# A change to a kernel

A Trainium2 kernel in raw Bass. Each change is traced through the code before it is run; then its result is given, and at the end why.

## The inputs

From the reference program:

~~~python
D_MODEL = 1024
BATCH = 1
SEQ = 256
DEPTH = 1
GRID_W = 64
EPS = 1e-6
GLA_HEADS = 4
GLA_DK = 64
GLA_DV = 128
GLA_RANK = 16
GLA_NORMALIZER = 16.0
GLA_CHUNK = 64
ATT_HEADS = 8
ATT_KV_HEADS = 2
ATT_DH = 64
Q_BLOCK = 128
ROPE_THETA = 10000.0
N_EXPERTS = 32
TOP_K = 4
D_FF = D_MODEL
SWIGLU_ALPHA = 1.702
SWIGLU_LIMIT = 7.0
EXPERT_BLOCK = 256
GLA_QK = GLA_HEADS * GLA_DK
GLA_V = GLA_HEADS * GLA_DV
ATT_Q = ATT_HEADS * ATT_DH
ATT_KV = ATT_KV_HEADS * ATT_DH
D_MIX = GLA_V + ATT_Q
IN_SPLITS = (GLA_QK, GLA_QK, GLA_V, GLA_V, GLA_RANK, GLA_RANK, ATT_Q, ATT_KV, ATT_KV)
D_IN = GLA_QK * 2 + GLA_V * 2 + GLA_RANK * 2 + ATT_Q + ATT_KV * 2
kernel_name = "hybrid_gla_axialgqa_moe_encoder"
_drawn_inputs = setup_inputs
def setup_inputs(seed: int = 0) -> dict:
    key = jax.random.key(seed)
    ks = jax.random.split(key, 20)
    f32 = jnp.float32
    L = DEPTH
    def nrm(k, shape, scale):
        return jax.random.normal(k, shape, f32) * scale
    def gain(k, shape):
        return 1.0 + 0.05 * jax.random.normal(k, shape, f32)
    return {
        "x": nrm(ks[0], (BATCH, SEQ, D_MODEL), 1.0),
        "mix_norm_g": gain(ks[1], (L, D_MODEL)),
        "w_in": nrm(ks[2], (L, D_MODEL, D_IN), D_MODEL ** -0.5),
        "w_gate_f": nrm(ks[3], (L, GLA_RANK, GLA_QK), GLA_RANK ** -0.5),
        "b_gate_f": nrm(ks[4], (L, GLA_QK), 0.1),
        "w_gate_b": nrm(ks[5], (L, GLA_RANK, GLA_QK), GLA_RANK ** -0.5),
        "b_gate_b": nrm(ks[6], (L, GLA_QK), 0.1),
        "gla_head_g": gain(ks[7], (L, GLA_DV)),
        "q_norm_g": gain(ks[8], (L, ATT_DH)),
        "k_norm_g": gain(ks[9], (L, ATT_DH)),
        "w_out": nrm(ks[10], (L, D_MIX, D_MODEL), D_MIX ** -0.5),
        "ffn_norm_g": gain(ks[11], (L, D_MODEL)),
        "w_router": nrm(ks[12], (L, D_MODEL, N_EXPERTS), D_MODEL ** -0.5),
        "b_router": nrm(ks[13], (L, N_EXPERTS), 0.01),
        "w1": nrm(ks[14], (L, N_EXPERTS, D_MODEL, 2 * D_FF), D_MODEL ** -0.5),
        "b1": nrm(ks[15], (L, N_EXPERTS, 2 * D_FF), 0.02),
        "w2": nrm(ks[16], (L, N_EXPERTS, D_FF, D_MODEL), D_FF ** -0.5),
        "b2": nrm(ks[17], (L, N_EXPERTS, D_MODEL), 0.02),
        "final_norm_g": gain(ks[18], (D_MODEL,)),
    }
def setup_inputs(seed=0):
    import zlib
    import numpy as np
    out = dict(_drawn_inputs(seed))
    spreads = {}
    factors = {'q_norm_g': 4.03, 'k_norm_g': 3.393, 'b1': 5.42, 'b2': 6.244}
    for name, (base, spread) in spreads.items():
        noise = np.random.default_rng([zlib.crc32(name.encode()), seed]).standard_normal(out[name].shape)
        drawn = base * np.exp(spread * noise) if base else spread * noise
        out[name] = __import__('jax').numpy.asarray(drawn.astype(out[name].dtype))
    for name, factor in factors.items():
        out[name] = (out[name] * factor).astype(out[name].dtype)
    return out
~~~

## The kernel

This version passes the check below. Parts that the changes do not touch are left out, as marked.

~~~python
from contextlib import ExitStack
import numpy as np
import concourse.bass as bass
from concourse import mybir
F32 = mybir.dt.float32
I32 = mybir.dt.int32
U32 = mybir.dt.uint32
BF16 = mybir.dt.bfloat16
ALU = mybir.AluOpType
ACT = mybir.ActivationFunctionType
AX = mybir.AxisListType
P = 128
SEQ = 256
TILES = SEQ // P
D = 1024
KD = D // P
# ... lines 17 to 21 left out
HEADS, KV_HEADS, DH = 8, 2, 64
ROPE_THETA = 10000.0
EXPERTS, TOP_K, FF = 32, 4, 1024
# ... lines 25 to 35 left out
CAP = 64
GROUPS = P // CAP
ROUNDS = SEQ // CAP
FG = FF // GROUPS
SUB = FG // P
SLOTS = 16
SLOT = 2048
B1_ROWS = (32, 64)
FIN_G_ROW = 96
# ... lines 45 to 50 left out
UNROLL = 4
# ... lines 52 to 57 left out
def shape_constants():
    p = np.arange(P)
    ident = np.eye(P)
    iota = np.tile(np.arange(CAP), (P, GROUPS))
    before = (p[:, None] < p[None, :]) * 1.0
    ones = np.ones((P, P))
# ... lines 64 to 76 left out
def encoder_layer(nc, x, w_in, w_out, w_router, w1, b1, w2, b2, gate_w, columns, rows, final_g,
                  c_keep, c_front, later, split, out):
    ctx = ExitStack()
    with ctx:
# ... lines 81 to 86 left out
        tok = sb("tok", [P, TILES, D])
        ckeep = sb("ckeep", [P, 4 * P])
        ident, iota, before, ones = (ckeep[:, i * P:(i + 1) * P] for i in range(4))
        biases = sb("biases", [P, D])
        b2_sb = biases[0:EXPERTS, :]
        b1_sb = [biases[r:r + GROUPS, :] for r in B1_ROWS]
        split_sb = sb("split_sb", [P, P])
        wr_sb = sb("wr_sb", [P, KD, EXPERTS])
# ... lines 95 to 97 left out
        stat = sb("stat", [P, 144])
        extra = sb("extra", [1, 4], I32)
        fin_g = biases[FIN_G_ROW:FIN_G_ROW + 1, :]
# ... lines 101 to 157 left out
        logit = back(TILES, EXPERTS)
# ... lines 159 to 161 left out
        chosen = back(TILES, EXPERTS)
# ... lines 163 to 169 left out
        gatedT = back(TILES, P)
        xg = back(KD * CAP)
        assert back.at <= KD * SEQ
        reuse = Carve(work, at_gatedT)
        hit = reuse(TILES, TOP_K * EXPERTS)
        back = Carve(work, KD * SEQ + EARLY * SLOT)
        at_glu = back.at
        glu = back(FG)
        lin = back(FG)
        sig = back(FG)
        hidT = back(SUB, P)
        part0 = back(TILES * D // 2).bitcast(BF16).rearrange("p (t d) -> p t d", d=D)
        gateT = back(SEQ)
        res = back(D // GROUPS)
        reuse = Carve(work, at_glu)
        left = reuse(TILES, D)
        assert back.at <= WORK
        parts12 = tok.bitcast(BF16).rearrange("p t (i d) -> p t i d", i=PARTS - 1)
        parts = [[part0[:, t, :]] + [parts12[:, t, i, :] for i in range(PARTS - 1)] for t in range(TILES)]
        bank = [ctx.enter_context(nc.psum_tensor(f"bank{i}", [P, 512], F32))[:, :] for i in range(8)]
        names = """x0_in x1_in ident_in col_in const_in w_out_att_in w_out_gla_in fin_g_in fin_g_ps stored
# ... lines 191 to 193 left out
            gv_sb gr_sig swish_ps sg_done qkT_ps qkT_sb
            score_ps nmax_done prob_done prob_normed probT_ps probT_a probT_v attT_ps attT_sb att_used
            backward_ps mix_ps mix_a mix_done ogla_ps ogla_sq ogla_var ogla_rstd ogla_sb
            glaT_ps glaT_v glaT_a h_ps h_done hsq var2 rstd2 hT_ps hT_v hT_a
            n2_done part0 left1 part1 part2
# ... lines 199 to 205 stand in the diff
        slot_in = [sem(f"slot_in{s}") for s in range(SLOTS)]
        early_in = [sem(f"early_in{s}") for s in range(EARLY)]
        b1_in = [sem(f"b1_in{i}") for i in range(2)]
        Y = (0, 1, 3, 4)
        block = ctx.enter_context(nc.Block())
# ... lines 211 to 214 left out
        def by_half(chunk):
            return chunk.rearrange("p (j n) -> p j n", n=D)
        @block.sync
        def _(sp):
            sp.dma_start(h[:, 0, :], x[0:P, :]).then_inc(S.x0_in, 16)
            sp.dma_start(ckeep, c_keep).then_inc(S.ident_in, 16)
            sp.dma_start(h[:, 1, :], x[P:SEQ, :]).then_inc(S.x1_in, 16)
            sp.dma_start(col, columns).then_inc(S.col_in, 16)
            for k in range(KD):
                sp.dma_start(w_in_sb[:, k, :], w_in[k * P:(k + 1) * P, :]).then_inc(win_in[k], 16)
                if k == 2:
                    sp.dma_start(cfront, c_front).then_inc(S.const_in, 16)
                    sp.dma_start(row, rows).then_inc(S.const_in, 16)
                    sp.dma_start(wg[0:2 * RANK, :], gate_w).then_inc(S.const_in, 16)
            sp.dma_start(later_sb, later).then_inc(S.const_in, 16)
            sp.dma_start(wr_sb, w_router.rearrange("p (k e) -> p k e", e=EXPERTS)).then_inc(S.const_in, 16)
            for r in B1_ROWS:
# ... lines 232 to 237 stand in the diff
                    .then_inc(S.w_out_att_in, 16)
            sp.dma_start(w_out_gla, w_out[0:GLA_V, :].rearrange("(k p) n -> p k n", p=P)).then_inc(S.w_out_gla_in, 16)
            def load(to, loaded, e, r):
                if r < W1_CHUNKS:
                    sp.dma_start(to, w1[e, r * P:(r + 1) * P, :]).then_inc(loaded, 16)
# ... lines 243 to 251 stand in the diff
                load(early[i], early_in[i], (SLOTS + i) // PER_EXPERT, (SLOTS + i) % PER_EXPERT)
            for s in range(9):
                sp.wait_ge(S.pass3, min(KD, ((s + 1) * SLOT - 1) // D_IN + 1))
                first_ring(s)
            sp.wait_ge(S.kk_done, 1)
            load_early(0)
            sp.wait_ge(S.mix_ps, 2)
            for s in range(9, 12):
                first_ring(s)
            sp.wait_ge(S.attT_ps, ATT_PAIRS)
            for i in range(1, EARLY):
                load_early(i)
            sp.wait_ge(S.att_used, 1)
            for s in range(12, 14):
                first_ring(s)
# ... lines 267 to 274 stand in the diff
                c = SLOTS + used
                q, r = divmod(c, PER_EXPERT)
                if r == 0:
                    sp.wait_ge(S.chunk_used, it * PER_BODY + ((q - 2) * PER_EXPERT + W1_CHUNKS))
                    load_b1(q, e)
                sp.wait_ge(S.chunk_used, it * PER_BODY + (used + 1))
                load(slot(slot_of(c)), slot_in[slot_of(c)], e, r)
            for c in range(FIRST, FIRST + SLOTS):
                q, r = divmod(c, PER_EXPERT)
                sp.wait_ge(S.chunk_used, c - FIRST + 1)
                if r == 0:
                    sp.wait_ge(S.chunk_used, (q - 2) * PER_EXPERT + W1_CHUNKS)
                    load_b1(q, q)
                load(slot(slot_of(c)), slot_in[slot_of(c)], q, r)
            bodies = EXPERTS // UNROLL
            with sp.Fori(0, rounds * bodies + (bodies - 1)) as it:
                for used in range(FIRST, FIRST + PER_BODY):
                    refill(it, used, (it * UNROLL + (SLOTS + used) // PER_EXPERT) % EXPERTS)
            last = rounds * bodies + (bodies - 1)
            for used in range(FIRST, PER_BODY - SLOTS):
                refill(last, used, EXPERTS - UNROLL + (SLOTS + used) // PER_EXPERT)
# ... lines 296 to 302 stand in the diff
        def _(pool):
            minus_half = stat[:, 64:96]
            pool.memset(minus_half, -0.5).then_inc(S.pool_step, 1)
            pool.wait_ge(S.pool_step, 1)
            def rsqrt(to, of, n):
# ... lines 308 to 313 left out
            pool.tensor_tensor(wr_sb, wr_sb, ffn_g.rearrange("p (k o) -> p k o", o=1).broadcast_to([P, KD, EXPERTS]), ALU.mult)\
# ... lines 315 to 319 left out
            pool.tensor_tensor(sg8, sg8, head_g.rearrange("p (o d) -> p o d", o=1).broadcast_to([P, TILES * GLA_HEADS, DV]),
                               ALU.mult).then_inc(S.sg_done, 1)
            pool.wait_ge(S.ogla_var, 1)
            rsqrt(stat[:, 56:64], stat[:, 48:56], 8).then_inc(S.ogla_rstd, 1)
            for t in range(TILES):
                pool.wait_ge(S.var2, t + 1)
                rsqrt(stat[:, 4 + t:5 + t], stat[:, 2 + t:3 + t], 1).then_inc(S.rstd2, 1)
                if t == 0:
                    pool.wait_ge(S.n2_done, 1)
                    pool.wait_ge(S.part0, 1)
                    pool.tensor_tensor(left[:, 0, :], tok[:, 0, :], parts[0][0], ALU.subtract).then_inc(S.left1, 1)
            for t in range(TILES):
                pool.wait_ge(S.part1, t + 1)
                pool.tensor_tensor(parts[t][2], left[:, t, :], parts[t][1], ALU.subtract).then_inc(S.part2, 1)
            for t in range(TILES):
                pool.wait_ge(S.var3, t + 1)
                rsqrt(stat[:, 4 + t:5 + t], stat[:, 2 + t:3 + t], 1).then_inc(S.rstd3, 1)
        @block.scalar
        def _(act):
            act.wait_ge(S.x0_in, 16)
            nc.scalar.activation(rot.rearrange("p a b -> p (a b)")[:, 0:D], h[:, 0, :], ACT.Square,
                                 accum_out=stat[:, 0:1]).then_inc(S.sq_done, 1)
            act.wait_ge(S.col_in, 16)
            for k in (2, 3, 6, 7):
                act.wait_ge(S.xT_ps, k // 2 + 1)
                nc.scalar.activation(turned[:, k, :], bank[7][:, (k % 2) * SEQ:(k % 2 + 1) * SEQ], ACT.Copy,
                                     scale=mix_g[:, k:k + 1]).then_inc(S.xT_a, 1)
            act.wait_ge(S.rms_ps, 1)
            nc.scalar.activation(rms, bank[6][:, 0:SEQ], ACT.Copy).then_inc(S.rms_sb, 1)
            act.wait_ge(S.rstd_done, TILES)
            act.wait_ge(S.pass1, 1)
            for t in range(TILES):
                inv = stat[:, 4 + t:5 + t]
                nc.scalar.activation(raw[:, t, 0:ATT_Q].rearrange("p (b k d) -> p k b d", k=KV_HEADS, d=DH),
                                     bank[3 + t][:, :].rearrange("p (k b d) -> p k b d", k=KV_HEADS, d=DH), ACT.Copy,
                                     scale=inv).then_inc(S.raw_sb, 1)
            for t in range(TILES):
                inv = stat[:, 4 + t:5 + t]
                nc.scalar.activation(raw[:, t, ATT_Q:QK], bank[5][:, t * SEQ:t * SEQ + ATT_KV], ACT.Copy,
                                     scale=inv).then_inc(S.raw_sb, 1)
                nc.scalar.activation(av[:, t, :], bank[5][:, t * SEQ + ATT_KV:(t + 1) * SEQ], ACT.Copy,
                                     scale=inv).then_inc(S.raw_sb, 1)
# ... lines 362 to 364 left out
            nc.scalar.activation(gA, gA, ACT.Exp, scale=-1.0).then_inc(S.gabs, 1)
# ... lines 366 to 368 left out
            nc.scalar.activation(rot, raw, ACT.Square).then_inc(S.raw_sq, 1)
            act.wait_ge(S.arg_done, 1)
            nc.scalar.activation(gX, gA, ACT.Exp, scale=1.0 / GLA_NORMALIZER).then_inc(S.exp_done, 1)
            act.wait_ge(S.exp_done, 1)
            nc.scalar.activation(gA, gA, ACT.Exp, scale=-1.0 / GLA_NORMALIZER).then_inc(S.exp_done, 1)
            act.wait_ge(S.arg_done, 2)
            nc.scalar.activation(gB, gB, ACT.Exp, scale=1.0 / GLA_NORMALIZER).then_inc(S.exp_done, 1)
            nc.scalar.activation(gM, gM, ACT.Exp, scale=1.0 / GLA_NORMALIZER).then_inc(S.exp_done, 1)
            act.wait_ge(S.pass2, KD)
            for t in range(TILES):
                nc.scalar.activation(gv[:, t, :], bank[6 + t][:, :], ACT.Copy, scale=stat[:, 4 + t:5 + t]).then_inc(S.gv_sb, 1)
            act.wait_ge(S.pass3, KD)
            for t in range(TILES):
                nc.scalar.activation(sg[:, t, :], bank[3 + t][:, :], ACT.Sigmoid, scale=stat[:, 4 + t:5 + t]).then_inc(S.gr_sig, 1)
            def weights_out(i):
# ... lines 384 to 386 left out
                nc.scalar.activation(probT[:, 0, :], bank[6][:, :], ACT.Copy).then_inc(S.probT_a, 1)
            def gla_scores(pair):
                act.wait_ge(S.mix_ps, pair + 1)
                nc.scalar.activation(mix[2 * pair], bank[3][:, :], ACT.Copy).then_inc(S.mix_a, 1)
# ... lines 391 to 406 left out
            for j in range(2):
                act.wait_ge(S.attT_ps, 2 * j + 2)
                nc.scalar.activation(turned[:, 4 + 2 * j:6 + 2 * j, :], bank[j][:, :].rearrange("p (b t) -> p b t", t=SEQ),
                                     ACT.Copy).then_inc(S.attT_sb, 1)
            act.wait_ge(S.ogla_ps, 1)
            for t in range(TILES):
                nc.scalar.activation(tok[:, t, 0:GLA_V], bank[3 + t][:, :], ACT.Square).then_inc(S.ogla_sq, 1)
            act.wait_ge(S.glaT_ps, 2)
            nc.scalar.activation(turned[:, 0:4, P:SEQ], bank[2][:, :].rearrange("p (k t) -> p k t", t=P),
                                 ACT.Copy).then_inc(S.glaT_a, 1)
            for t in range(TILES):
                act.wait_ge(S.h_done, 2 * t + 2)
                nc.scalar.activation(left[:, t, :], h[:, t, :], ACT.Square, accum_out=stat[:, t:t + 1]).then_inc(S.hsq, 1)
                if t == 0:
                    act.wait_ge(S.rstd2, 1)
                    nc.scalar.activation(parts[0][0], h[:, 0, :], ACT.Copy, scale=stat[:, 4:5]).then_inc(S.part0, 1)
            for t in range(TILES):
                act.wait_ge(S.hT_ps, 2 * t + 2)
                nc.scalar.activation(turned[:, 4:8, t * P:(t + 1) * P], bank[(2, 7)[t]][:, :].rearrange("p (k t) -> p k t", t=P),
                                     ACT.Copy).then_inc(S.hT_a, 1)
            act.wait_ge(S.rstd2, 2)
            nc.scalar.activation(parts[1][0], h[:, 1, :], ACT.Copy, scale=stat[:, 5:6]).then_inc(S.part0, 1)
            for t in range(TILES):
                act.wait_ge(S.left1, t + 1)
                nc.scalar.activation(parts[t][1], left[:, t, :], ACT.Copy).then_inc(S.part1, 1)
            act.wait_ge(S.top_done, 1)
            for t in range(TILES):
                nc.scalar.activation(weight[:, t, :], logit[:, t, :], ACT.Exp, bias=stat[:, 6 + t:7 + t])\
                    .then_inc(S.wexp_done, 1)
            def expert(n):
# ... lines 437 to 443 stand in the diff
                    .then_inc(S.gatedT_sb, 1)
                act.wait_ge(S.chunk_used, (n + 1) * PER_EXPERT)
                nc.scalar.activation(res, bank[2][:, :], ACT.Copy).then_inc(S.res_ready, 1)
            for n in range(UNROLL):
                expert(n)
            bodies = EXPERTS // UNROLL
            act.wait_ge(S.extra_done, 1)
            rounds = act.value_load(extra[0:1, 0:1], min_val=0, max_val=ROUNDS - 1)
            with act.Fori(1, rounds * bodies + bodies) as it:
# ... lines 453 to 461 stand in the diff
            def step(ins):
                steps[0] += 1
                ins.then_inc(S.dve_step, 1)
                dve.wait_ge(S.dve_step, steps[0])
            def mean_eps(out_, in_, n):
                return nc.vector.tensor_scalar(out_, in_, 1.0 / n, EPS, ALU.mult, ALU.add)
            dve.wait_ge(S.x1_in, 16)
            step(nc.vector.scalar_tensor_tensor(swp.rearrange("p a b -> p (a b)")[:, 0:D], h[:, 1, :], 1.0, h[:, 1, :],
                                                ALU.mult, ALU.mult, accum_out=stat[:, 1:2]))
            dve.wait_ge(S.sq_done, 1)
            for t in range(TILES):
                mean_eps(stat[:, 2 + t:3 + t], stat[:, t:t + 1], D).then_inc(S.var_done, 1)
            dve.wait_ge(S.col_in, 16)
            for k in (0, 1, 4, 5):
                dve.wait_ge(S.xT_ps, k // 2 + 1)
                nc.vector.tensor_scalar(turned[:, k, :], bank[6][:, (k % 2) * SEQ:(k % 2 + 1) * SEQ], mix_g[:, k:k + 1], None,
                                        ALU.mult).then_inc(S.xT_v, 1)
            dve.wait_ge(S.rstd_done, TILES)
            dve.wait_ge(S.ident_in, 16)
            for t in range(TILES):
                last = nc.vector.tensor_scalar(diag[:, t * P:(t + 1) * P], ident, stat[:, 4 + t:5 + t], None, ALU.mult)
            last.then_inc(S.diag_done, 1)
            dve.wait_ge(S.const_in, 16 * 8)
            for i, g in enumerate((q_g, k_g)):
                scale = DH ** -0.5 if i == 0 else 1.0
                for t in range(TILES):
                    nc.vector.scalar_tensor_tensor(tab[:, i, 0, t * DH:(t + 1) * DH], cos[:, t, :], scale, g,
                                                   ALU.mult, ALU.mult)
# ... lines 490 to 498 left out
            nc.vector.tensor_tensor(zg[0:2 * RANK, :], bank[2][0:2 * RANK, 0:SEQ], rms[0:2 * RANK, :], ALU.mult).then_inc(S.zg_sb, 1)
            rms2 = rms.rearrange("p (o t) -> p o t", o=1).broadcast_to([P, 2, SEQ])
            for i, scale in enumerate((DK ** -0.5, 1.0)):
                nc.vector.scalar_tensor_tensor(gqk[:, i, :].rearrange("p (g t) -> p g t", g=2),
                                               bank[i][:, :].rearrange("p (g t) -> p g t", g=2), scale, rms2,
                                               ALU.mult, ALU.mult).then_inc(S.gqk_sb, 1)
# ... lines 505 to 532 left out
            mean_eps(stat[:, 8:28], stat[:, 28:48], DH).then_inc(S.hvar_done, 1)
# ... lines 534 to 548 left out
            nc.vector.tensor_tensor(rot.rearrange("p t (h d) -> p (t h) d", d=DH), rot.rearrange("p t (h d) -> p (t h) d", d=DH),
                                    stat[:, 28:48].rearrange("p (h o) -> p h o", o=1).broadcast_to([P, TILES * NH, DH]),
                                    ALU.mult).then_inc(S.rope_done, 1)
# ... lines 552 to 556 left out
            for d in range(2):
                nc.vector.tensor_tensor(pairs(gX, d), pairs(gX, d), q2, ALU.mult).then_inc(S.gla_ready, 1)
                nc.vector.tensor_tensor(pairs(gA, d), pairs(gA, d), k2, ALU.mult).then_inc(S.gla_ready, 1)
# ... lines 560 to 564 left out
            for d in range(2):
                nc.vector.tensor_tensor(pairs(gB, d), pairs(gB, d), q2, ALU.mult).then_inc(S.gla_ready, 1)
# ... lines 567 to 587 left out
            def row_maxima(i):
# ... lines 589 to 594 left out
                nc.vector.tensor_scalar(nm, nm, -1.0, None, ALU.mult).then_inc(S.nmax_done, 1)
# ... lines 596 to 624 left out
            for t in range(TILES):
                nc.vector.scalar_tensor_tensor(sg[:, t, :], bank[3 + t][:, :], stat[:, 4 + t:5 + t], sg[:, t, :],
                                               ALU.mult, ALU.mult).then_inc(S.swish_ps, 1)
# ... lines 628 to 641 left out
            mean_eps(stat[:, 48:56], stat[:, 56:64], DV).then_inc(S.ogla_var, 1)
            dve.wait_ge(S.ogla_rstd, 1)
            dve.wait_ge(S.sg_done, 1)
            for t in range(TILES):
                last = nc.vector.tensor_tensor(g8[:, t, :, :], bank[3 + t][:, :].rearrange("p (h d) -> p h d", d=DV),
                                               stat[:, 56 + 4 * t:60 + 4 * t].rearrange("p (h o) -> p h o", o=1)
                                               .broadcast_to([P, GLA_HEADS, DV]), ALU.mult)
            step(last)
            for t in range(TILES):
                nc.vector.tensor_tensor(tok[:, t, 0:GLA_V], tok[:, t, 0:GLA_V], sg[:, t, :], ALU.mult)\
# ... lines 652 to 654 left out
            for t in range(TILES):
                dve.wait_ge(S.h_ps, t + 1)
                for nb in range(2):
                    nc.vector.tensor_tensor(h[:, t, nb * 512:(nb + 1) * 512], bank[Y[2 * t + nb]][:, :],
                                            h[:, t, nb * 512:(nb + 1) * 512], ALU.add).then_inc(S.h_done, 1)
                dve.wait_ge(S.hsq, t + 1)
                mean_eps(stat[:, 2 + t:3 + t], stat[:, t:t + 1], D).then_inc(S.var2, 1)
                if t == 0:
                    dve.wait_ge(S.rstd2, 1)
                    nc.vector.tensor_scalar(tok[:, 0, :], h[:, 0, :], stat[:, 4:5], None, ALU.mult).then_inc(S.n2_done, 1)
# ... lines 665 to 668 left out
            dve.wait_ge(S.rstd2, 2)
            step(nc.vector.tensor_scalar(tok[:, 1, :], h[:, 1, :], stat[:, 5:6], None, ALU.mult))
            dve.wait_ge(S.part0, 2)
            dve.wait_ge(S.left1, 1)
            nc.vector.tensor_tensor(left[:, 1, :], tok[:, 1, :], parts[1][0], ALU.subtract).then_inc(S.left1, 1)
# ... lines 674 to 680 stand in the diff
                last = nc.vector.max(top[:, t, :], logit[:, t, :])
            step(last)
            for t in range(TILES):
                last = nc.vector.tensor_scalar(stat[:, 6 + t:7 + t], top[:, t, 0:1], -1.0, None, ALU.mult)
            last.then_inc(S.top_done, 1)
            topu = topi.bitcast(U32).rearrange("p (t k) -> p t k", k=8)
            for t in range(TILES):
                last = nc.vector.max_index(topu[:, t, :], top[:, t, :], logit[:, t, :])
            step(last)
            step(nc.vector.tensor_copy(topf, topu))
# ... lines 691 to 693 left out
                                               topf[:, t, 0:TOP_K].rearrange("p (k o) -> p k o", o=1).broadcast_to([P, TOP_K, EXPERTS]),
                                               ALU.is_equal)
            step(last)
            for t in range(TILES):
                last = nc.vector.tensor_reduce(chosen[:, t, :], hit[:, t, :].rearrange("p (k e) -> p e k", e=EXPERTS), AX.X, ALU.add)
# ... lines 699 to 705 stand in the diff
                dve.wait_ge(S.wexp_done, TILES)
                step(nc.vector.tensor_tensor(weight, weight, chosen, ALU.mult))
                step(nc.vector.tensor_reduce(stat[:, 8:10], weight, AX.X, ALU.add))
                step(nc.vector.reciprocal(stat[:, 10:12], stat[:, 8:10]))
                step(nc.vector.memset(gate_t, 0.0))
                for t in range(TILES):
                    for r in range(ROUNDS):
                        last = nc.vector.tensor_scalar(gate_t[:, t, r * EXPERTS:(r + 1) * EXPERTS], weight[:, t, :],
                                                       stat[:, 10 + t:11 + t], None, ALU.mult)
                last.then_inc(S.tables_done, 1)
                for r in range(1, ROUNDS):
# ... lines 717 to 723 stand in the diff
                step(nc.vector.tensor_reduce(stat[0:1, 16:17], stat[0:1, 13:12 + ROUNDS], AX.X, ALU.add))
                nc.vector.tensor_copy(extra[0:1, 0:1], stat[0:1, 16:17]).then_inc(S.extra_done, 1)
                dve.wait_ge(S.tables_done, 1)
            def gather_mask(n):
                for t in range(TILES):
                    last = nc.vector.tensor_scalar(onehot[:, t, :], iota[:, 0:CAP], rank_t[:, t, bass.ds(n, 1)], None,
                                                   ALU.is_equal)
                last.then_inc(S.onehot_ready, 1)
            def gathered_out(n):
                dve.wait_ge(S.gathered, n + 1)
                nc.vector.tensor_tensor(xg.rearrange("p (k c) -> p k c", c=CAP), bank[6][:, :].rearrange("p (k c) -> p k c", c=CAP),
                                        ffn_g.rearrange("p (k o) -> p k o", o=1).broadcast_to([P, KD, CAP]), ALU.mult)\
                    .then_inc(S.xg_ready, 1)
            def expert(n):
                dve.wait_ge(S.gatedT_ps, n)
                for t in range(TILES):
                    last = nc.vector.tensor_scalar(gated[:, t, :], iota, rank_t[:, t, bass.ds(n, 1)],
                                                   gate_t[:, t, bass.ds(n, 1)], ALU.is_equal, ALU.mult)
                last.then_inc(S.gated_ready, 1)
                dve.wait_ge(S.gathered, n + 1)
                gather_mask(n + 1)
                dve.wait_ge(S.chunk_used, n * PER_EXPERT + W1_CHUNKS)
                nc.vector.tensor_scalar(glu, bank[2][:, :], LIMIT, None, ALU.min).then_inc(S.glu_ready, 1)
                nc.vector.tensor_scalar(lin, bank[5][:, :], LIMIT, -LIMIT, ALU.min, ALU.max).then_inc(S.dve_step, 1)
                dve.wait_ge(S.dve_step, n * 2 + (base + 1))
                nc.vector.scalar_tensor_tensor(lin, lin, 1.0, glu, ALU.add, ALU.mult).then_inc(S.dve_step, 1)
                dve.wait_ge(S.dve_step, n * 2 + (base + 2))
                dve.wait_ge(S.sig_ready, n + 1)
                nc.vector.tensor_tensor(lin, lin, sig, ALU.mult).then_inc(S.hid_ready, 1)
                gathered_out(n + 1)
# ... lines 754 to 757 left out
            nc.vector.tensor_copy(gateT[0:EXPERTS, :], bank[7][0:EXPERTS, 0:SEQ]).then_inc(S.gateT_sb, 1)
            base = steps[0]
            for n in range(UNROLL):
                expert(n)
            bodies = EXPERTS // UNROLL
            dve.wait_ge(S.extra_done, 1)
            rounds = dve.value_load(extra[0:1, 0:1], min_val=0, max_val=ROUNDS - 1)
            with dve.Fori(1, rounds * bodies + bodies) as it:
                for q in range(UNROLL):
                    expert(it * UNROLL + q)
# ... lines 768 to 786 stand in the diff
            pe.wait_ge(S.ident_in, 16)
            pe.wait_ge(S.x0_in, 16)
            pe.wait_ge(S.x1_in, 16)
            for pair in range(KD // 2):
                if pair >= 2:
                    pe.wait_ge(S.xT_v if pair == 2 else S.xT_a, 2)
                for k in (2 * pair, 2 * pair + 1):
                    for t in range(TILES):
                        o = (k % 2) * SEQ + t * P
                        last = nc.tensor.transpose(bank[6 + pair % 2][:, o:o + P], h[:, t, k * P:(k + 1) * P], ident)
                last.then_inc(S.xT_ps, 1)
            def xT(k, t=None):
                return turned[:, k, :] if t is None else turned[:, k, t * P:(t + 1) * P]
            for k in range(KD):
                pe.wait_ge(win_in[k], 16)
                pe.wait_ge((S.xT_v, S.xT_a)[k // 2 % 2], 2 * (k // 4) + k % 2 + 1)
                a, z = k == 0, k == KD - 1
                def put(o, l, r, first):
                    return mm(o, l, r, start=a and first, stop=z, skip_group_check=True)
                w = w_in_sb[:, k, :]
                put(bank[2][0:2 * RANK, 0:SEQ], w[:, C_ZG:C_AQ], xT(k), True)
                for i, c0 in enumerate((C_GQ, C_GK)):
                    for pair in range(2):
                        put(bank[i][:, pair * SEQ:(pair + 1) * SEQ], w[:, c0 + pair * P:c0 + (pair + 1) * P], xT(k), pair == 0)
                for t in range(TILES):
                    put(bank[3 + t][:, :], xT(k, t), w[:, C_AQ:C_AK], True)
                    last = put(bank[5][:, t * SEQ:(t + 1) * SEQ], xT(k, t), w[:, C_AK:D_IN], t == 0)
# ... lines 814 to 946 left out
            def turn_heads(k0, done):
                for t, b in enumerate((5, 2)):
                    for k in range(4):
                        last = nc.tensor.transpose(bank[b][:, k * P:(k + 1) * P], tok[:, t, (k0 + k) * P:(k0 + k + 1) * P], ident)
# ... lines 951 to 953 left out
            for t in range(TILES):
                if t == 1:
                    pe.wait_ge(S.ogla_sb, TILES)
                for k in range(4):
                    for nb in range(2):
                        last = mm(bank[Y[2 * t + nb]][:, :], xT(4 + k, t), w_out_att[:, k, nb * 512:(nb + 1) * 512],
                                  start=k == 0, stop=False, skip_group_check=True)
# ... lines 961 to 964 left out
            for t in range(TILES):
                pe.wait_ge((S.glaT_v, S.glaT_a)[t], 1)
                for k in range(4):
                    for nb in range(2):
                        last = mm(bank[Y[2 * t + nb]][:, :], xT(k, t), w_out_gla[:, k, nb * 512:(nb + 1) * 512],
                                  start=False, stop=k == 3, skip_group_check=True)
                last.then_inc(S.h_ps, 1)
            pe.wait_ge(S.wr_done, 1)
            for t in range(TILES):
                for half, b in enumerate(((5, 2), (6, 7))[t]):
                    pe.wait_ge(S.h_done, 2 * t + half + 1)
                    for k in range(4):
                        kb = half * 4 + k
                        last = nc.tensor.transpose(bank[b][:, k * P:(k + 1) * P], h[:, t, kb * P:(kb + 1) * P], ident)
                    last.then_inc(S.hT_ps, 1)
            for t in range(TILES):
# ... lines 981 to 1005 stand in the diff
                for k in range(KD):
                    for i in range(PARTS):
                        for t in range(TILES):
# ... lines 1009 to 1021 stand in the diff
                if first and c < SLOTS:
                    pe.wait_ge(slot_in[c], 16)
                    return slot(c)
                if first and c < FIRST:
                    pe.wait_ge(early_in[c - SLOTS], 16)
# ... lines 1027 to 1039 stand in the diff
                    for j in range(GROUPS):
                        for g in range(2):
                            last = mm(bank[(2, 5)[g]][j * CAP:(j + 1) * CAP, :], xg[:, k * CAP:(k + 1) * CAP],
# ... lines 1043 to 1065 stand in the diff
                        for j in range(GROUPS):
                            last = mm(bank[2][j * CAP:(j + 1) * CAP, :], hidT[:, s, half * CAP:(half + 1) * CAP],
                                      chunk[:, half, j * 512:(j + 1) * 512], start=s == 0 and half == 0,
                                      stop=s == SUB - 1 and half == GROUPS - 1, skip_group_check=True)
                    last.then_inc(S.chunk_used, 1)
# ... lines 1071 to 1078 stand in the diff
            with pe.Fori(1, rounds * bodies + bodies) as it:
# ... lines 1080 to 1093 stand in the diff
    from concourse.bass_utils import run_bass_kernel_spmd
    def by_partition(v):
        return np.asarray(v).reshape(-1, P).T
    gate_w = np.zeros((2 * RANK, 2 * GLA_QK), np.float32)
    gate_w[0:RANK, 0:GLA_QK] = np.asarray(w_gate_f)[0]
# ... lines 1099 to 1103 left out
    arrays = {
# ... lines 1105 to 1107 left out
        "w_router": np.asarray(w_router)[0].reshape(KD, P, EXPERTS).transpose(1, 0, 2).reshape(P, KD * EXPERTS),
        "w1": np.asarray(w1)[0],
        "b1": np.asarray(b1)[0],
# ... lines 1111 to 1119 left out
        "split": (i[None, :] // CAP == np.arange(GROUPS)[:, None]).astype(np.float32),
# ... lines 1121 to 1131 left out
~~~

## The check

Each version is built for the chip and then run in the instruction-level simulator with its race detector on. The run must end, and the outputs must be finite and agree with the reference within bounds. A version can fail by a data race, a semaphore race, a deadlock, NaN or inf, wrong values, a read of memory that it has not written, or a refusal by the build. The simulator fills memory that was never written with NaN and refuses most reads of bytes that still belong to an earlier tile.

## Change 1, to the kernel above

~~~diff
--- before.py
+++ after.py
@@ -199,7 +199,7 @@
             logit_ps top_done wexp_done chosen_done rank_ps count_ps tables_done gateT_ps gateT_sb extra_done
             onehot_ready gathered xg_ready glu_ready sig_ready hid_ready combined
             gated_ready gatedT_ps gatedT_sb hidT_ps hidT_sb res_ready chunk_used
-            y_done ysq var3 rstd3 fin_done
+            y_done y_gained ysq ysum var3 rstd3 fin_a fin_v
             act_step dve_step pool_step""".split()
         S = type("Semaphores", (), {n: sem(n) for n in names})
         win_in = [sem(f"win_in{k}") for k in range(KD)]
@@ -232,6 +232,11 @@
                 sp.dma_start(split_sb[r:r + GROUPS, :], split).then_inc(S.const_in, 16)
             sp.dma_start(b2_sb, b2).then_inc(S.const_in, 16)
             sp.dma_start(fin_g, final_g).then_inc(S.fin_g_in, 16)
+            def load_b1(n, e):
+                sp.dma_start(b1_sb[n % 2].rearrange("j (g f) -> j g f", g=2),
+                             b1[e].rearrange("(g j f) -> j g f", g=2, j=GROUPS)).then_inc(b1_in[n % 2], 16)
+            load_b1(0, 0)
+            load_b1(1, 1)
             for kv in range(KV_HEADS):
                 sp.dma_start(w_out_att[kv * DH:(kv + 1) * DH, :, :],
                              w_out[GLA_V + kv * 4 * DH:GLA_V + (kv + 1) * 4 * DH, :].rearrange("(b p) n -> p b n", p=DH))\
@@ -243,9 +248,6 @@
                 else:
                     s = r - W1_CHUNKS
                     sp.dma_start(by_half(to), w2[e].rearrange("(j s p) n -> s p j n", j=GROUPS, p=P)[s]).then_inc(loaded, 16)
-            def load_b1(n, e):
-                sp.dma_start(b1_sb[n % 2].rearrange("j (g f) -> j g f", g=2),
-                             b1[e].rearrange("(g j f) -> j g f", g=2, j=GROUPS)).then_inc(b1_in[n % 2], 16)
             def first_ring(s):
                 load(slot(s), slot_in[s], s // PER_EXPERT, s % PER_EXPERT)
             def load_early(i):
@@ -267,8 +269,6 @@
             sp.wait_ge(S.h_ps, TILES)
             for s in range(14, SLOTS):
                 first_ring(s)
-            load_b1(0, 0)
-            load_b1(1, 1)
             sp.wait_ge(S.extra_done, 1)
             rounds = sp.value_load(extra[0:1, 0:1], min_val=0, max_val=ROUNDS - 1)
             def refill(it, used, e):
@@ -296,7 +296,7 @@
             for t in range(TILES):
                 for nb in range(2):
                     cols = slice(nb * 512, (nb + 1) * 512)
-                    sp.wait_ge(S.fin_done, 2 * t + nb + 1)
+                    sp.wait_ge((S.fin_a, S.fin_v)[nb], t + 1)
                     sp.dma_start(out[t * P:(t + 1) * P, cols], tok[:, t, cols]).then_inc(S.stored, 16)
             sp.wait_ge(S.stored, 16 * 2 * TILES)
         @block.gpsimd
@@ -437,7 +437,7 @@
                 act.wait_ge(S.glu_ready, n + 1)
                 nc.scalar.activation(sig, glu, ACT.Sigmoid, scale=ALPHA).then_inc(S.sig_ready, 1)
                 act.wait_ge(S.hidT_ps, n + 1)
-                nc.scalar.activation(hidT, bank[7][:, :].rearrange("p (s q) -> p s q", q=P), ACT.Copy)\
+                nc.scalar.activation(hidT, bank[5][:, :].rearrange("p (s q) -> p s q", q=P), ACT.Copy)\
                     .then_inc(S.hidT_sb, 1)
                 act.wait_ge(S.gatedT_ps, n + 1)
                 nc.scalar.activation(gatedT, bank[7][:, 0:SEQ].rearrange("p (t q) -> p t q", q=P), ACT.Copy)\
@@ -453,9 +453,14 @@
                 for q in range(UNROLL):
                     expert(it * UNROLL + q)
             for t in range(TILES):
-                act.wait_ge(S.y_done, t + 1)
-                nc.scalar.activation(tok[:, t, :], h[:, t, :], ACT.Square,
-                                     accum_out=stat[:, t:t + 1]).then_inc(S.ysq, 1)
+                for nb in range(2):
+                    act.wait_ge(S.y_done, 2 * t + nb + 1)
+                    nc.scalar.activation(left[:, t, nb * 512:(nb + 1) * 512], h[:, t, nb * 512:(nb + 1) * 512], ACT.Square,
+                                         accum_out=stat[:, 8 + 2 * t + nb:9 + 2 * t + nb]).then_inc(S.ysq, 1)
+            for t in range(TILES):
+                act.wait_ge(S.rstd3, t + 1)
+                act.wait_ge(S.y_gained, t + 1)
+                nc.scalar.activation(tok[:, t, 0:512], tok[:, t, 0:512], ACT.Copy, scale=stat[:, 4 + t:5 + t]).then_inc(S.fin_a, 1)
         @block.vector
         def _(dve):
             steps = [0]
@@ -674,7 +679,7 @@
             dve.wait_ge(S.logit_ps, 1)
             dve.wait_ge(S.rstd2, TILES)
             for t in range(TILES):
-                last = nc.vector.scalar_tensor_tensor(logit[:, t, :], bank[5][:, t * EXPERTS:(t + 1) * EXPERTS],
+                last = nc.vector.scalar_tensor_tensor(logit[:, t, :], bank[3][:, t * EXPERTS:(t + 1) * EXPERTS],
                                                       stat[:, 4 + t:5 + t], router_b, ALU.mult, ALU.add)
             step(last)
             for t in range(TILES):
@@ -699,7 +704,7 @@
             last.then_inc(S.chosen_done, 1)
             step(nc.vector.memset(rank_t, -1.0))
             dve.wait_ge(S.rank_ps, 1)
-            ranks = bank[2][:, 0:TILES * EXPERTS].rearrange("p (t e) -> p t e", e=EXPERTS)
+            ranks = bank[0][:, 0:TILES * EXPERTS].rearrange("p (t e) -> p t e", e=EXPERTS)
             step(nc.vector.scalar_tensor_tensor(rank, ranks, 1.0, chosen, ALU.add, ALU.mult))
             step(nc.vector.tensor_scalar(rank_t[:, :, 0:EXPERTS], rank, -1.0, None, ALU.add))
             def tables():
@@ -717,7 +722,7 @@
                     last = nc.vector.tensor_scalar(rank_t[:, :, r * EXPERTS:(r + 1) * EXPERTS], rank, -1.0 - CAP * r, None, ALU.add)
                 step(last)
                 dve.wait_ge(S.count_ps, 1)
-                step(nc.vector.tensor_reduce(stat[0:1, 12:13], bank[7][0:1, 0:EXPERTS], AX.X, ALU.max))
+                step(nc.vector.tensor_reduce(stat[0:1, 12:13], bank[1][0:1, 0:EXPERTS], AX.X, ALU.max))
                 for r in range(1, ROUNDS):
                     last = nc.vector.tensor_scalar(stat[0:1, 12 + r:13 + r], stat[0:1, 12:13], CAP * r + 0.5, None, ALU.is_gt)
                 step(last)
@@ -768,19 +773,26 @@
             for t in range(TILES):
                 dve.wait_ge(S.combined, rounds * (TILES * EXPERTS) + (TILES * (EXPERTS - 1) + t + 1))
                 for nb in range(2):
-                    last = nc.vector.tensor_tensor(h[:, t, nb * 512:(nb + 1) * 512], bank[Y[2 * t + nb]][:, :],
-                                                   h[:, t, nb * 512:(nb + 1) * 512], ALU.add)
-                last.then_inc(S.y_done, 1)
-            for t in range(TILES):
-                dve.wait_ge(S.ysq, t + 1)
-                mean_eps(stat[:, 2 + t:3 + t], stat[:, t:t + 1], D).then_inc(S.var3, 1)
-            dve.wait_ge(S.fin_g_ps, 1)
-            for t in range(TILES):
-                dve.wait_ge(S.rstd3, t + 1)
+                    nc.vector.tensor_tensor(h[:, t, nb * 512:(nb + 1) * 512], bank[Y[2 * t + nb]][:, :],
+                                            h[:, t, nb * 512:(nb + 1) * 512], ALU.add).then_inc(S.y_done, 1)
+            for t in range(TILES):
+                if t == 0:
+                    dve.wait_ge(S.fin_g_ps, 1)
+                dve.wait_ge(S.y_done, 2 * t + 2)
                 for nb in range(2):
                     cols = slice(nb * 512, (nb + 1) * 512)
-                    nc.vector.scalar_tensor_tensor(tok[:, t, cols], h[:, t, cols], stat[:, 4 + t:5 + t], bank[(2, 5)[nb]][:, :],
-                                                   ALU.mult, ALU.mult).then_inc(S.fin_done, 1)
+                    last = nc.vector.tensor_tensor(tok[:, t, cols], h[:, t, cols], bank[5 + nb][:, :], ALU.mult)
+                last.then_inc(S.y_gained, 1)
+                dve.wait_ge(S.ysq, 2 * t + 2)
+                nc.vector.tensor_tensor(stat[:, t:t + 1], stat[:, 8 + 2 * t:9 + 2 * t], stat[:, 9 + 2 * t:10 + 2 * t], ALU.add)\
+                    .then_inc(S.ysum, 1)
+                dve.wait_ge(S.ysum, t + 1)
+                mean_eps(stat[:, 2 + t:3 + t], stat[:, t:t + 1], D).then_inc(S.var3, 1)
+            for t in range(TILES):
+                dve.wait_ge(S.rstd3, t + 1)
+                dve.wait_ge(S.y_gained, t + 1)
+                nc.vector.tensor_scalar(tok[:, t, 512:D], tok[:, t, 512:D], stat[:, 4 + t:5 + t], None, ALU.mult)\
+                    .then_inc(S.fin_v, 1)
         @block.tensor
         def _(pe):
             mm = nc.tensor.matmul
@@ -981,25 +993,36 @@
                 for k in range(KD):
                     if k % 4 == 0:
                         pe.wait_ge((S.hT_v, S.hT_a)[k // 4], t + 1)
-                    last = mm(bank[5][:, t * EXPERTS:(t + 1) * EXPERTS], xT(k, t), wr_sb[:, k, :], start=k == 0, stop=k == KD - 1)
+                    last = mm(bank[3][:, t * EXPERTS:(t + 1) * EXPERTS], xT(k, t), wr_sb[:, k, :], start=k == 0, stop=k == KD - 1)
             last.then_inc(S.logit_ps, 1)
+            def split_of(n):
+                return split_sb[B1_ROWS[n]:B1_ROWS[n] + GROUPS, :]
+            def start_hidden(n, q, it):
+                pe.wait_ge(b1_in[q % 2], (it * (UNROLL // 2) + (q // 2 + 1)) * 16)
+                for g in (1, 0):
+                    if g == 0 and n is not None:
+                        pe.wait_ge(S.res_ready, n)
+                    mm(bank[(2, 5)[g]][:, :], split_of(q % 2), b1_sb[q % 2][:, g * FG:(g + 1) * FG], start=True, stop=False,
+                       skip_group_check=True)
+            start_hidden(None, 0, 0)
             pe.wait_ge(S.chosen_done, 1)
-            mm(bank[2][:, 0:EXPERTS], before, chosen[:, 0, :], start=True, stop=True)
-            mm(bank[2][:, EXPERTS:2 * EXPERTS], ones, chosen[:, 0, :], start=True, stop=False)
-            mm(bank[2][:, EXPERTS:2 * EXPERTS], before, chosen[:, 1, :], start=False, stop=True).then_inc(S.rank_ps, 1)
-            mm(bank[7][:, 0:EXPERTS], ones, chosen[:, 0, :], start=True, stop=False)
-            mm(bank[7][:, 0:EXPERTS], ones, chosen[:, 1, :], start=False, stop=True).then_inc(S.count_ps, 1)
-            def start_rows():
+            mm(bank[0][:, 0:EXPERTS], before, chosen[:, 0, :], start=True, stop=True)
+            mm(bank[0][:, EXPERTS:2 * EXPERTS], ones, chosen[:, 0, :], start=True, stop=False)
+            mm(bank[0][:, EXPERTS:2 * EXPERTS], before, chosen[:, 1, :], start=False, stop=True).then_inc(S.rank_ps, 1)
+            mm(bank[1][:, 0:EXPERTS], ones, chosen[:, 0, :], start=True, stop=False)
+            mm(bank[1][:, 0:EXPERTS], ones, chosen[:, 1, :], start=False, stop=True).then_inc(S.count_ps, 1)
+            def turn_gates():
                 pe.wait_ge(S.tables_done, 1)
-                pe.wait_ge(S.extra_done, 1)
                 for t in range(TILES):
                     last = nc.tensor.transpose(bank[7][0:EXPERTS, t * P:(t + 1) * P], gate_t[:, t, 0:EXPERTS], ident)
                 last.then_inc(S.gateT_ps, 1)
-                pe.wait_ge(S.gateT_sb, 1)
-                for t in range(TILES):
-                    for nb in range(2):
-                        mm(bank[Y[2 * t + nb]][:, :], gateT[0:EXPERTS, t * P:(t + 1) * P], b2_sb[:, nb * 512:(nb + 1) * 512],
-                           start=True, stop=False, skip_group_check=True)
+            def start_row(i):
+                t, nb = divmod(i, 2)
+                if i == 0:
+                    pe.wait_ge(S.gateT_sb, 1)
+                    pe.wait_ge(S.extra_done, 1)
+                mm(bank[Y[i]][:, :], gateT[0:EXPERTS, t * P:(t + 1) * P], b2_sb[:, nb * 512:(nb + 1) * 512],
+                   start=True, stop=False, skip_group_check=True)
             def gather(n):
                 pe.wait_ge(S.onehot_ready, n + 1)
                 pe.wait_ge(S.xg_ready, n)
@@ -1009,13 +1032,12 @@
                             last = mm(bank[6][:, k * CAP:(k + 1) * CAP], parts[t][i][:, k * P:(k + 1) * P], onehot[:, t, :],
                                       start=i == 0 and t == 0, stop=i == PARTS - 1 and t == TILES - 1)
                 last.then_inc(S.gathered, 1)
-            def combine(t, stop=False):
-                for j in range(GROUPS):
-                    last = mm(bank[Y[2 * t + j]][:, :], gatedT[j * CAP:(j + 1) * CAP, t, :], res[j * CAP:(j + 1) * CAP, :],
-                              start=False, stop=stop, skip_group_check=True)
-                last.then_inc(S.combined, 1)
-            def split_of(n):
-                return split_sb[B1_ROWS[n]:B1_ROWS[n] + GROUPS, :]
+            def combine(i, stop=False):
+                t, j = divmod(i, 2)
+                last = mm(bank[Y[i]][:, :], gatedT[j * CAP:(j + 1) * CAP, t, :], res[j * CAP:(j + 1) * CAP, :],
+                          start=False, stop=stop, skip_group_check=True)
+                if j == 1:
+                    last.then_inc(S.combined, 1)
             def loaded(q, r, it):
                 c = q * PER_EXPERT + r
                 first = isinstance(it, int)
@@ -1027,13 +1049,9 @@
                     return early[c - SLOTS]
                 pe.wait_ge(slot_in[slot_of(c)], (it * LOADS_PER_BODY + ((c - EARLY) // SLOTS + 1)) * 16)
                 return slot(slot_of(c))
-            def expert(n, q, it, first=False):
-                pe.wait_ge(b1_in[q % 2], (it * (UNROLL // 2) + (q // 2 + 1)) * 16)
-                for g in (1, 0):
-                    if g == 0 and not first:
-                        pe.wait_ge(S.res_ready, n)
-                    mm(bank[(2, 5)[g]][:, :], split_of(q % 2), b1_sb[q % 2][:, g * FG:(g + 1) * FG], start=True, stop=False,
-                       skip_group_check=True)
+            def expert(n, q, it, first=False, second=False):
+                if not first:
+                    start_hidden(n, q, it)
                 pe.wait_ge(S.xg_ready, n + 1)
                 for k in range(W1_CHUNKS):
                     chunk = loaded(q, k, it)
@@ -1043,23 +1061,24 @@
                                       chunk[:, g * FF + j * FG:g * FF + (j + 1) * FG], start=False, stop=k == KD - 1,
                                       skip_group_check=True)
                     last.then_inc(S.chunk_used, 1)
-                if first:
-                    start_rows()
-                else:
-                    combine(0)
+                    if second and k % 2 == 0:
+                        start_row(k // 2)
+                    if not first and k % 2 == 1:
+                        combine(k // 2)
                 gather(n + 1)
                 pe.wait_ge(S.hid_ready, n + 1)
-                pe.wait_ge(S.gatedT_sb, n)
                 for s in range(SUB):
-                    last = nc.tensor.transpose(bank[7][:, s * P:(s + 1) * P], lin[:, s * P:(s + 1) * P], ident)
+                    last = nc.tensor.transpose(bank[5][:, s * P:(s + 1) * P], lin[:, s * P:(s + 1) * P], ident)
                 last.then_inc(S.hidT_ps, 1)
-                if not first:
-                    combine(1)
                 pe.wait_ge(S.gated_ready, n + 1)
-                pe.wait_ge(S.hidT_sb, n + 1)
+                if first:
+                    pe.wait_ge(S.gateT_sb, 1)
+                else:
+                    pe.wait_ge(S.gatedT_sb, n)
                 for t in range(TILES):
                     last = nc.tensor.transpose(bank[7][:, t * P:(t + 1) * P], gated[:, t, :], ident)
                 last.then_inc(S.gatedT_ps, 1)
+                pe.wait_ge(S.hidT_sb, n + 1)
                 for s in range(W2_CHUNKS):
                     chunk = by_half(loaded(q, W1_CHUNKS + s, it))
                     for half in range(GROUPS):
@@ -1071,8 +1090,9 @@
             for t in range(TILES):
                 pe.wait_ge(S.part2, t + 1)
             gather(0)
+            turn_gates()
             for q in range(UNROLL):
-                expert(q, q, 0, first=q == 0)
+                expert(q, q, 0, first=q == 0, second=q == 1)
             bodies = EXPERTS // UNROLL
             pe.wait_ge(S.extra_done, 1)
             rounds = pe.value_load(extra[0:1, 0:1], min_val=0, max_val=ROUNDS - 1)
@@ -1080,14 +1100,14 @@
                 for q in range(UNROLL):
                     expert(it * UNROLL + q, q, it)
             pe.wait_ge(S.res_ready, rounds * EXPERTS + EXPERTS)
-            for t in range(TILES):
-                combine(t, stop=True)
-                if t == 0:
-                    pe.wait_ge(S.fin_g_in, 16)
-                    for nb in range(2):
-                        last = mm(bank[(2, 5)[nb]][:, :], ones[FIN_G_ROW:FIN_G_ROW + 1, :], fin_g[:, nb * 512:(nb + 1) * 512],
-                                  start=True, stop=True)
-                    last.then_inc(S.fin_g_ps, 1)
+            for i in range(4):
+                combine(i, stop=True)
+            pe.wait_ge(S.fin_g_in, 16)
+            pe.wait_ge(S.xg_ready, rounds * EXPERTS + (EXPERTS + 1))
+            for nb in range(2):
+                last = mm(bank[5 + nb][:, :], ones[FIN_G_ROW:FIN_G_ROW + 1, :], fin_g[:, nb * 512:(nb + 1) * 512],
+                          start=True, stop=True)
+            last.then_inc(S.fin_g_ps, 1)
 def kernel(x, mix_norm_g, w_in, w_gate_f, b_gate_f, w_gate_b, b_gate_b, gla_head_g, q_norm_g, k_norm_g,
            w_out, ffn_norm_g, w_router, b_router, w1, b1, w2, b2, final_norm_g):
     import concourse.bacc as bacc
~~~

### Trace

**Step 1. Hunks in order.**
- Names: `fin_done` goes; `y_gained`, `ysum`, `fin_a`, `fin_v` arrive.
- SP: `load_b1` and its first two calls move before the w_out loads (`biases` rows 32-33 and 64-65, `b1_in`).
- SP tail: stores wait on `fin_a` for nb 0 and `fin_v` for nb 1.
- ACT expert: hidT is read from bank 5 instead of 7.
- ACT tail: squares go by halves into `left`, sums into stat 8-11, then a scaling of tok columns 0-511.
- DVE: logits come from bank 3, ranks from bank 0, counts from bank 1; a new tail with fin_g in banks 5 and 6.
- PE: logits, ranks and counts change banks; `start_hidden(None, 0, 0)` is issued early; `turn_gates` and `start_row` replace `start_rows`; `combine(i)` is spread over the W1 loop; hidT turns in bank 5; fin_g goes to banks 5 and 6.

**Step 2. Early b1 loads.** Do rows 32-33 and 64-65 hold anything else? `biases` is its own tensor; b2 takes rows 0-31 and fin_g row 96. Each load adds 16 to its own semaphore, and `start_hidden` waits for `(it * (UNROLL // 2) + (q // 2 + 1)) * 16`: 16 for q=0 and q=1, 32 for q=2 and q=3. The reload for q=2 still waits `chunk_used` at `(q - 2) * PER_EXPERT + W1_CHUNKS`, which W1 of expert 0 raises after the bias matmul that reads the row. `const_in` still gets eight increments. `load_b1` is defined before its first call.

**Step 3. Logits in bank 3.** Who last used it? Y is (0,1,3,4), so DVE reads bank 3 for the third `h_done`. PE passes `pe.wait_ge(S.h_done, 2 * t + half + 1)` with values 1 to 4 before any logit matmul, so all four Y banks have been drained. The t=1 start clears bits in the bank, but the t=0 columns are complete and only bits are lost. DVE reads bank 3 after `logit_ps`.

**Step 4. `start_hidden(None, 0, 0)`.** It writes bank 5, then bank 2, before `chosen_done`. Both held h transposes for t=0. The logit loop waits `hT_v` and `hT_a` up to 2, and ACT's t=0 copy reads bank 2, so that reader is finished. The DVE copy lines behind `hT_v` are left out; ACT takes banks 2 and 7, which leaves 5 and 6 for DVE, and those waits cover them. With n None no `res_ready` wait is made, and none is due. Does anything clear the bits of banks 2 or 5 before W1 of expert 0? Ranks use 0, counts 1, gather 6, gates 7. The bias survives. `split_sb` has arrived: DVE waited `const_in` for 128 long before the `h_done` that PE saw.

**Step 5. Ranks and counts.** Banks 0 and 1 are drained by step 3, and PE waits `chosen_done`. DVE reads bank 0 before `tables_done`, and bank 1 in the reduce that precedes `extra_done`. The next writers of these banks are `start_row` matmuls; `start_row(0)` waits both `gateT_sb` and `extra_done`, and the later rows follow it on PE. The logit read of bank 3 precedes `chosen_done`. No overlap remains.

**Step 6. `turn_gates`.** The `extra_done` wait was dropped here. Was it needed for bank 7? It protected the count read, which is now in bank 1. Bank 7's earlier reader is ACT's second hT copy, covered by `hT_a` of 2. `tables_done` covers gate_t, and DVE writes only rank_t afterwards. Could PE and DVE wait on each other? PE does gather(0), then the transposes, without needing anything DVE does after gather_mask(0); DVE's copy is printed before its experts. The lines between are left out, but any order of gathered_out(0) and the gateT copy can proceed. gateT lies after part0, past the 2048 floats that `left` covers.

**Step 7. Expert 0.** W1 (k=0..7), gather(1), `hid_ready` 1, hidT transposes into bank 5. DVE's lin read of bank 5 precedes `hid_ready`. Then `gated_ready` 1 and `gateT_sb` 1: the gateT copy out of bank 7 is done before gated transposes write there. `gatedT_ps` becomes 1, then `hidT_sb` 1 is needed. ACT's order is sig (after `glu_ready`, from DVE), hidT (after `hidT_ps`), gatedT, res; each wait after the first is fed by an earlier PE instruction. No cycle.

**Step 8. Expert 1 and a middle expert.** `start_hidden(1, 1, 0)` writes bank 5 after PE saw `hidT_sb` 1, so ACT has finished with it, and bank 2 after `res_ready` 1. In W1, k=0,2,4,6 give start_row 0..3 and k=1,3,5,7 give combine 0..3, so each bank's start precedes its first accumulate. combine reads res and gatedT of expert 0: ACT writes gatedT before res, and `res_ready` 1 has been seen; ACT is strict FIFO. ACT overwrites gatedT only after `gatedT_ps` 2, issued on PE after all four combines, and the Trainium skill's tensor engine page says matmuls complete in program order. res is overwritten after `chunk_used` 24, later still. The bank 7 wait is `gatedT_sb` n. For n=5 the same holds with 5. hidT is overwritten only after ACT has itself seen `chunk_used` n*12, the end of the previous W2.

**Step 9. Counts at the end.** Two `combined` increments come per expert except the first: 62 + 64*rounds, then i=1 and i=3 add two. DVE waits 63 + 64*rounds for t=0, reached when banks 0 and 1 are final; for t=1 it waits 64, when 3 and 4 are. `xg_ready` totals one plus 32 per round, i.e. rounds*32+33, which equals PE's wait; so bank 6 is drained before fin_g. Bank 5's last reader finished by `hidT_sb`.

**Step 10. The tail.** DVE raises `y_done` to 4 without waiting on ACT. ACT writes `left`, which lies over glu, lin, sig and hidT; their last reads precede the final combine, hence `y_done`. stat 8-11 were last read in the tables, whose results fed everything since. The accumulator output is used as an overwrite, as with `stat[:, t]` twice before. DVE waits `y_done` 2t+2 before rereading h, then writes tok, whose parts were last read by the last gather, before `combined`. `tensor_tensor` has one PSUM input, which is legal. `ysq` 2 then 4, `ysum` 1 then 2, `var3` feeds the pool, `rstd3` returns. ACT scales columns 0-511 and DVE 512-1023 after `y_gained`: disjoint bytes. The stores wait `fin_a`/`fin_v` at t+1. The value is h·g·rstd in another order of products.

**Step 11. Weighing.** No place gave a fault. The riskiest new access is bank 5 shared by the linear half of the hidden layer, the hidT transposes and the next bias start; `pe.wait_ge(S.hid_ready, n + 1)` and `pe.wait_ge(S.hidT_sb, n + 1)` close both sides. What stays open is only the left-out lines around the DVE gateT copy. The forecast is a pass.

Verdict before the run: it passes the check (chance of passing: 88 in 100).

### Result

The version passed the check.

## Why change 1 passed

A near version failed with a data race:

~~~text
PsumBankConflict: PSUM bank conflict (core 0): PE WRITE(bank6) and the earlier DVE READ(bank6) both use PSUM bank 6, partitions 0-31, and nothing orders them: the earlier instruction is DVE instruction #474 and engine PE is only synchronized with DVE instructions through #473.
Prior Instruction I-1515 : DVE TensorTensor wait:S[gathered]>=R[DVE_tmp_1512] out=[dt.float32@work_set+1408:[[14080, 128], [1, 512]]] in=[dt.float32@bank6_set:[[512, 128], [1, 512]], dt.float32@col_set+8:[[20, 128], [1, 8], [0, 64]]] op=AluOpType.mult  update:S[xg_ready]++1
[cut]
~~~

From that version to this one:

~~~diff
--- before.py
+++ after.py
@@ -779,4 +779,5 @@
                 if t == 0:
                     dve.wait_ge(S.fin_g_ps, 1)
+                dve.wait_ge(S.y_done, 2 * t + 2)
                 for nb in range(2):
                     cols = slice(nb * 512, (nb + 1) * 512)
@@ -1103,4 +1104,5 @@
                 combine(i, stop=True)
             pe.wait_ge(S.fin_g_in, 16)
+            pe.wait_ge(S.xg_ready, rounds * EXPERTS + (EXPERTS + 1))
             for nb in range(2):
                 last = mm(bank[5 + nb][:, :], ones[FIN_G_ROW:FIN_G_ROW + 1, :], fin_g[:, nb * 512:(nb + 1) * 512],
~~~

It holds because the last gain matmuls cannot reach bank 6 before DVE has emptied it. Change 1 moves that output to `bank[5 + nb][:, :]`, so bank 6 is now written after the last `gathered_out(n + 1)` has read it. In the DVE expert, `hid_ready` is raised before that read. PE's wait on `hid_ready` therefore covers the DVE work before the read, not the read itself.

The deciding line is `pe.wait_ge(S.xg_ready, rounds * EXPERTS + (EXPERTS + 1))`. The read increments `xg_ready`: one before the loop and one per expert give 32·rounds + 33, exactly the waited value.

The near version lacks this line. It also lacks `dve.wait_ge(S.y_done, 2 * t + 2)`, which makes DVE wait for its own writes of `h` and plays no part in this message. The message names a DVE TensorTensor reading `bank6_set` that updates `xg_ready`, DVE #474, with PE synchronized only through #473. The PE write is not named; it is likely the `fin_g` matmul with nb = 1. The kernel before the change sent `fin_g` to banks 2 and 5, so bank 6 was not involved.

The rule is that two engines on one bank and one quadrant of 32 partitions need an order. It comes from the message and the Trainium skill's PSUM page, which calls such a collision a hardware error. A chip run of the near version: not run.

The trace in hindsight. The forecast was right. Step 9 decided it: it recounted `xg_ready` as rounds*32+33, equal to PE's wait, and concluded that "bank 6 is drained before fin_g". The near version's message shows the race without that wait. Step 11 instead ranked bank 5 as the riskiest access; its two waits do close that bank.

Step 6 says too much in two places. `turn_gates` waits for `tables_done`, and the calls of `gather_mask(0)` and `tables()` stand in left-out lines, so "without needing anything DVE does after gather_mask(0)" is not shown by the printed code. After `tables_done` DVE writes `stat` and `extra` as well as `rank_t`, though not `gate_t`. The `combined` counts (63 and 64, each plus 64·rounds), eight `const_in` increments, the `b1_in` values 16 and 32, and `chunk_used` 24 all recount.

Steps 4 and 6 rested partly on left-out lines: the DVE copy behind `hT_v`, and the place of `gathered_out(0)` beside the gateT copy. The pass settles both doubts for the simulator only.

To carry over. When a change moves a late matmul output into a PSUM bank that another engine drains in a loop, check that the matmul's engine waits, at its full count, for the last drain's own semaphore or for one raised by a later compute instruction of the draining engine, rather than for one raised earlier in the same iteration.
